# AdaLN-modulated mLSTM attention block followed by a convolutional feed-forward network

A Trainium2 kernel in raw Bass, and a series of changes to it. Each change is traced through the code, then its result is given.

The kernel runs one layer on 256 tokens of width 2048: AdaLN modulation, a gated mLSTM with eight heads, an output projection, and an up-convolve-down feed-forward part. The SP queue streams weights into rings of slots (`m0`, `m1`, `raw`), ACT and the Vector engine split each weight half into `w_hi` and `w_lo`, and the PE multiplies the halves with split activations such as `hm_hi` and `hm_lo` into banks of `ps`. The input projection runs in two passes of 12 strips, the first over 6 of the 16 row tiles and the second over the other 10. The Pool engine makes constants, gate weights, masks and residual adds. Buffers sit at fixed offsets and some share bytes, and every order between engines comes from counted semaphores such as `raw_done`, `half_done`, `hm_made` and `m0_used`.

## The inputs

The reference program's inputs, by name, type and shape:

~~~text
x: float32 [1, 256, 2048]
c: float32 [1, 2048]
l0_w_mod: float32 [2048, 12288]
l0_b_mod: float32 [12288]
l0_w_in: float32 [2048, 6160]
l0_gate_bias: float32 [16]
l0_h_norm: float32 [2048]
l0_w_out: float32 [2048, 2048]
l0_w_up: float32 [2048, 11264]
l0_conv_w: float32 [3, 11264]
l0_conv_b: float32 [11264]
l0_w_down: float32 [5632, 2048]
l1_w_mod: float32 [2048, 12288]
l1_b_mod: float32 [12288]
l1_w_qkv: float32 [2048, 2560]
l1_q_norm: float32 [64]
l1_k_norm: float32 [64]
l1_sinks: float32 [32]
l1_w_out: float32 [2048, 2048]
l1_w_up: float32 [2048, 11264]
l1_conv_w: float32 [3, 11264]
l1_conv_b: float32 [11264]
l1_w_down: float32 [5632, 2048]
~~~

## The kernel

This version passes the check below. Parts that the changes do not touch are left out, as marked.

~~~python
import concourse.bass as bass
from concourse import mybir
from contextlib import ExitStack
def hybrid_mlstm_convffn_adaln_kernel(nc, x_d, c_d, w_mod, b_mod, w_in, gate_bias, h_norm, w_out,
                                      w_up, conv_w, conv_b, w_down, out_d):
    f32 = mybir.dt.float32
    f32r = mybir.dt.float32r
    ALU = mybir.AluOpType
    ACT = mybir.ActivationFunctionType
    ds = bass.ds
    P = 128
    SEQ, D = x_d.shape[1], x_d.shape[2]
    TB = SEQ // P
    KT = D // P
    H = gate_bias.shape[0] // 2
    DV = h_norm.shape[0] // H
    DK = (w_in.shape[1] - 2 * H * DV - 2 * H) // (2 * H)
    F = w_down.shape[0]
    FT = F // P
    COL_K, COL_V, COL_O, COL_G = H * DK, 2 * H * DK, 2 * H * DK + H * DV, 2 * H * DK + 2 * H * DV
    EPS, GATE_CAP = 1e-6, 15.0
    QUARTER = 512
    UNIT = D
    HALF = UNIT // 2
    assert (TB, KT, DK, DV, H) == (2, 16, 128, 256, 8) and FT == 44
    K_FIRST = 6
    PAIRS = (K_FIRST // 2, (KT - K_FIRST) // 2)
    PASS = ([("V", j) for j in range(4)] + [("O", j) for j in range(4)]
            + [("K", 0), ("K", 1), ("Q", 0), ("Q", 1)],
            [("K", 0), ("K", 1), ("Q", 0), ("Q", 1)]
            + [(kind, j) for j in range(4) for kind in "VO"])
    STRIPS = len(PASS[0])
    V_PASS1 = STRIPS * PAIRS[0]
    V_VO = V_PASS1 + 4 * PAIRS[1]
    V_OUT = V_PASS1 + STRIPS * PAIRS[1]
    STRIP_COL = {"K": COL_K, "Q": 0, "V": COL_V, "O": COL_O}
    U_OUT = V_OUT // 2
    CHUNKS = [16, 16, 12]
# ... lines 39 to 43 left out
    N_UNITS = u
    F_TILE = [0, 16, 32]
    OUT_ORDER = [(0, 0), (0, 1), (0, 2), (1, 0), (1, 1), (1, 2), (0, 3), (1, 3)] \
# ... lines 47 to 49 left out
    MOD_ORDER = [C_SC1, C_SH1, C_G1, C_SC2, C_SH2, C_G2]
    M0_COLS, M1_COLS = K_FIRST * P, (KT - K_FIRST) * P
    MODS_ALONE = 2 * KT
    MOD_SLOT = [V_PASS1 + p for p in (5, 7, 8, 10, 12, 13, 15, 17, 18)] \
# ... lines 54 to 57 left out
    MOD_WIDE = 2 * KT
    WIDE_LOADS = KT // 4
    MOD_LOAD = [V_PASS1 + 5, V_PASS1 + 6] + [max(V_PASS1 + 6, p + 11) for p in MOD_SLOT[:MOD_WIDE]] \
        + [V_OUT + 11, V_OUT + 11] + [max(V_OUT + 11, p + 11) for p in MOD_SLOT[MOD_WIDE:-4]]
    E_SCORES, E_PV, E_HT, E_HEAD = 6, 10, 14, 5
    E_GATE = 19
    ROW_KB = (96, 97, 98, 99, 100, 102, 111, 112)
    KQ_TURN = [PAIRS[1] * (s + 1) + 1 for s in range(4)]
    KQ_COPY = [r + 2 for r in KQ_TURN]
    with ExitStack() as ctx:
        def sem(name):
            return ctx.enter_context(nc.semaphore(name))
        KB = 1024
        BASE = (nc.sbuf_base + 63) // 64 * 64
        def place(name, shape, offset, dt=f32):
            return nc.alloc_sbuf_tensor_at(name, shape, dt, offset=BASE + offset)
# ... lines 74 to 95 left out
        V_END = 168 * KB + 4 * H * TB * (DV + 1)
# ... lines 97 to 119 left out
        conv_gate = place("conv_gate", [P, 2, SEQ], 80 * KB)
        conv_val = place("conv_val", [P, 2, SEQ], 82 * KB)
        act_full = place("act_full", [P, 2, SEQ], 84 * KB)
        up_sum = place("up_sum", [P, 2, SEQ], 86 * KB)
        ident = place("ident", [P, P], tail)
        ones = place("ones", [P, P], tail + 512)
        wg_hi = place("wg_hi", [P, 2 * H * KT], tail + 2 * KB, f32r)
        wg_lo = place("wg_lo", [P, 2 * H * KT], tail + 3 * KB, f32r)
        wg_raw = place("wg_raw", [P, KT, 2 * H], tail + 5 * KB)
        F_ROW0 = 8 * H
        m_row = place("m_row", [H, SEQ], tail + 5 * KB)
        ones_row = place("ones_row", [H, SEQ], tail + 4 * KB)
        y_tmp = place("y_tmp", [P, TB, QUARTER], tail + 2 * KB)
        cT = place("cT", [P, KT], tail + 6144)
        hnT = place("hnT", [P, KT], tail + 6208)
# ... lines 135 to 141 left out
        ps = ctx.enter_context(nc.psum_tensor("ps", [P, 8, 512], f32))
        m_rows_d = nc.dram_tensor("m_rows", [H, SEQ], f32, kind="Internal").ap()
        c_in, hn_in, cv_in, gb_in = sem("c_in"), sem("hn_in"), sem("cv_in"), sem("gb_in")
        sp_began = sem("sp_began")
        x_in = [sem(f"x_in{t}") for t in range(TB)]
        wg_in = sem("wg_in")
        consts_made = sem("consts_made")
        pool_step = sem("pool_step")
        m0_in = [sem(f"m0_in{s}") for s in range(8)]
        m0_used, m0_summed = sem("m0_used"), sem("m0_summed")
        m1_in = [sem(f"m1_in{s}") for s in range(3)]
        m1_used = sem("m1_used")
        half_in = [sem(f"half_in{s}") for s in range(8)]
        raw_in = [sem(f"raw_in{s}") for s in range(4)]
        raw_done = sem("raw_done")
        w_hi_made = sem("w_hi_made")
# ... lines 158 to 189 left out
        g_copied = sem("g_copied")
        low_taken, up_made, conv_done = sem("low_taken"), sem("up_made"), sem("conv_done")
        y_taken, y_seeded = sem("y_taken"), sem("y_seeded")
        m_out, v_ones = sem("m_out"), sem("v_ones")
        m_bc_in = [sem(f"m_bc_in{h}") for h in range(H)]
        scores_made = sem("scores_made")
        masked = sem("masked")
        exp_made, probs_made, pv_done = sem("exp_made"), sem("probs_made"), sem("pv_done")
        den_sq_made, h_ss_made, h_ms_made = sem("den_sq_made"), sem("h_ss_made"), sem("h_ms_made")
        h_scale_made = sem("h_scale_made")
        hT_ready, tanh_made, sig_made = sem("hT_ready"), sem("tanh_made"), sem("sig_made")
        gated_made, o_hi_made, o_made = sem("gated_made"), sem("o_hi_made"), sem("o_made")
        y_scaled = sem("y_scaled")
        x_added = sem("x_added")
        conv_base, tap1_made = sem("conv_base"), sem("tap1_made")
        silu_made, act_hi_made, prod_made = sem("silu_made"), sem("act_hi_made"), sem("prod_made")
        pair_done = sem("pair_done")
        out_stored = sem("out_stored")
        RAW0 = 8
        SUM_BANK = (3, 0)
        def m0_adds(i):
            return (1,) if i % 2 == 0 else (0, 1)
        def m0_added(i):
            return sum(len(m0_adds(j)) for j in range(i + 1)), sum(2 - len(m0_adds(j)) for j in range(i + 1))
        def mod_place(k):
            if MOD_WIDE <= k < 3 * KT:
                j = k - MOD_WIDE
                if j % 4 >= 2:
                    return mod_wide[:, j % 2, :], wide_in[j % 2], j // 4 + 1
                return mod_raw[:, j % 2, :], mod_in[j % 2], MOD_WIDE // 2 + j // 4 + 1
            return mod_raw[:, k % 2, :], mod_in[k % 2], k // 2 + 1 - (WIDE_LOADS if k >= 3 * KT else 0)
        def strip_of(vh):
            n = int(vh >= V_PASS1)
            m, kp = divmod(vh - n * V_PASS1, PAIRS[n])
            return n, n * STRIPS + m, n * PAIRS[0] + kp
        def strip_banks(m):
            return 4 + 2 * (m % 2)
# ... lines 227 to 233 left out
        def bank_heads(n, m, b):
            heads = 2 if PASS[n][m - n * STRIPS][0] in "VO" else 4
            return ps[:, strip_banks(m) + b, :].rearrange("p (h d) -> p h d", h=heads)
        def head_at(e, offset):
            h, rest = divmod(e - offset, E_HEAD)
            return h if rest == 0 and 0 <= h < H else None
        def wait_from_1(engine, semaphore, count):
            if count > 0:
                engine.wait_ge(semaphore, count)
        def mod_rows(t):
            return ds(t * P, P)
        def a_src(w, col):
            return w[:, ds(col, P)].rearrange("(k p) n -> p k n", p=P)
        def b_src(w, row, col):
            return w[ds(row, 4 * P), ds(col, QUARTER)].rearrange("(k p) n -> p k n", p=P)
        block = ctx.enter_context(nc.Block())
        @block.sync
        def _(sp):
            def load(use, src, shape_k, plus=0):
                sp.wait_ge(raw_done, plus * 2 + 2 * use + 2)
                sp.sem_inc(sp_began, 1)
                dst = raw[:, use % 4, :].rearrange("p (k n) -> p k n", k=shape_k)
                sp.dma_start(dst, src).then_inc(raw_in[use % 4], 16)
            def load_mod(m, tile, col, plus=0):
                k = m - MODS_ALONE
                dst, landed, _ = mod_place(k)
                if MOD_WIDE + 2 <= k < MOD_WIDE + 4:
                    sp.wait_ge(half_done, V_OUT)
                elif MOD_WIDE + 4 <= k < 3 * KT:
                    sp.wait_ge(mod_done, k - 1)
                else:
                    sp.wait_ge(mod_done, plus + k + 1)
                sp.sem_inc(sp_began, 1)
                sp.dma_start(dst, w_mod[mod_rows(tile), col:col + D]).then_inc(landed, 16)
            def wait_m0(i):
                added, summed = m0_added(i)
                sp.wait_ge(m0_used, added)
                sp.wait_ge(m0_summed, summed)
            def load_m0(i):
                n, rows = i // 8, 2 * (i % 8) * P
                if i >= 8:
                    wait_m0(i - 8)
                sp.dma_start(m0[:, i % 8, :].rearrange("p (j n) -> p j n", j=2),
                             w_mod[rows:rows + 2 * P, MOD_ORDER[n]:MOD_ORDER[n] + M0_COLS]
                             .rearrange("(j p) n -> p j n", p=P)).then_inc(m0_in[i % 8], 16)
            def load_m1(i):
                n, rows = i // KT, (i % KT) * P
                if i < 3:
                    wait_m0((14, 14, 15)[i])
                else:
                    sp.wait_ge(m1_used, i - 2)
                col = MOD_ORDER[n] + M0_COLS
                sp.dma_start(m1[:, i % 3, :], w_mod[rows:rows + P, col:col + M1_COLS])\
                  .then_inc(m1_in[i % 3], 16)
            def load_half(vh):
# ... lines 289 to 293 left out
                else:
                    sp.wait_ge(raw_done, vh + 1)
                sp.dma_start(raw[:, vh // 2 % 4, (vh % 2) * HALF:(vh % 2 + 1) * HALF]
                             .rearrange("p (k n) -> p k n", k=2),
                             w_in[2 * kp * P:2 * (kp + 1) * P, col:col + QUARTER]
                             .rearrange("(k p) n -> p k n", p=P)).then_inc(half_in[vh % 8], 16)
            def load_due_mods(vh):
                for k in range(3 * KT):
                    if MOD_LOAD[k] == vh:
                        if k < 2:
                            sp.wait_ge(m1_used, 2 * KT)
                        load_mod(MODS_ALONE + k, k % KT, MOD_ORDER[2 + k // KT])
            def load_up(n, i, r, plus=0):
                col = 2 * P * i + P * (F_TILE[n] + r // 2) + (F if r % 2 else 0)
                load(U_UP[n] + r, a_src(w_up, col), KT, plus)
# ... lines 309 to 363 left out
            for q in range(4):
                for t in range(TB):
                    sp.wait_ge(x_added, 2 + 2 * (4 + q) + t + 1)
                    sp.dma_start(out_d[0, t * P:(t + 1) * P, q * QUARTER:(q + 1) * QUARTER],
                                 x[:, t, q * QUARTER:(q + 1) * QUARTER]).then_inc(out_stored, 16)
            sp.wait_ge(out_stored, 16 * 4 * TB)
        @block.gpsimd
        def _(pool):
            pool.sem_inc(raw_done, RAW0)
            pool.sem_inc(mod_done, 2)
            pool.sem_inc(y_scaled, 4)
            pool.sem_inc(x_added, 2)
            pool.sem_inc(pair_done, 2)
            nc.gpsimd.memset(ident[:], 0.0).then_inc(pool_step, 1)
            pool.wait_ge(pool_step, 1)
            nc.gpsimd.affine_select(out=ident[:], in_=ident[:], compare_op=ALU.not_equal, fill=1.0,
                                    base=0, pattern=[[-1, P]], channel_multiplier=1)\
                     .then_inc(consts_made, 1)
            nc.gpsimd.memset(ones[:], 1.0).then_inc(consts_made, 1)
            nc.gpsimd.memset(ones_row[:], 1.0).then_inc(consts_made, 1)
            nc.gpsimd.memset(minus_half, -0.5).then_inc(consts_made, 1)
            def clear_acc(n):
                nc.gpsimd.memset(acc[:, n % 2, :], 0.0).then_inc(acc_cleared, 1)
                pool.wait_ge(acc_cleared, n + 1)
                col = MOD_ORDER[n]
                pool.dma_start(acc[0:1, n % 2, :], b_mod[col:col + D].rearrange("(a n) -> a n", a=1))\
                    .then_inc(acc_ready[n % 2], 16)
            pool.wait_ge(sq_made, TB)
            nc.gpsimd.tensor_scalar(ms, ss, 1.0 / D, EPS, ALU.mult, ALU.add).then_inc(ms_made, 1)
            pool.wait_ge(ms_made, 1)
            nc.gpsimd.tensor_tensor(rstd, ms, minus_half, ALU.pow).then_inc(rstd_made, 1)
            pool.wait_ge(colsum_done, 4)
            clear_acc(2)
# ... lines 397 to 401 left out
            for j in range(4):
                src = wg_raw[:, j // 2 * 8:j // 2 * 8 + 8, j % 2 * H:(j % 2 + 1) * H]
                hi = wg_hi[:, j * 8 * H:(j + 1) * 8 * H].rearrange("p (k h) -> p k h", h=H)
                lo = wg_lo[:, j * 8 * H:(j + 1) * 8 * H].rearrange("p (k h) -> p k h", h=H)
                nc.gpsimd.tensor_copy(hi, src).then_inc(wg_hi_made, 1)
                pool.wait_ge(wg_hi_made, j + 1)
                nc.gpsimd.tensor_tensor(lo, src, hi.bitcast(f32), ALU.subtract).then_inc(wg_made, 1)
            def mask(h):
                pool.wait_ge(exp_made, 2 * h + 2)
                own = weights[:].rearrange("p (b t) -> p b t", b=3)[:, 0:3:2, :]
                nc.gpsimd.affine_select(out=own, in_=own, compare_op=ALU.is_ge, fill=0.0, base=0,
                                        pattern=[[0, 2], [1, P]], channel_multiplier=-1)\
                         .then_inc(masked, 1)
            def head(h):
                pool.wait_ge(h_ms_made, 2 * h + 2)
                wait_from_1(pool, gated_made, 2 * h)
                nc.gpsimd.tensor_tensor(h_scale, h_ms, minus_half, ALU.pow).then_inc(h_scale_made, 1)
                pool.wait_ge(tanh_made, h + 1)
                nc.gpsimd.tensor_scalar(o_sig[:], o_sig[:], 0.5, 0.5, ALU.mult, ALU.add)\
                         .then_inc(sig_made, 1)
                if h + 1 < H:
                    mask(h + 1)
            nc.gpsimd.memset(v[:, :, :, DV], 1.0).then_inc(v_ones, 1)
            pool.wait_ge(m_made, 1)
            pool.dma_start(m_rows_d[:, :], m_row[:]).then_inc(m_out, 16)
            pool.wait_ge(m_out, 16)
            for h in range(H):
                pool.dma_start(m_bc[h][:], m_rows_d[h, :].partition_broadcast(P)).then_inc(m_bc_in[h], 16)
            mask(0)
            for h in range(5):
                head(h)
            pool.wait_ge(g_summed, 4)
            clear_acc(4)
            for h in range(5, H):
                head(h)
            def add_y(i):
                for t in range(TB):
                    pool.wait_ge(y_scaled, 4 + 2 * i + t + 1)
                    part = x[:, t, ds(i * QUARTER, QUARTER)]
                    nc.gpsimd.tensor_tensor(part, part, y_tmp[:, t, :], ALU.add).then_inc(x_added, 1)
            for t in range(TB):
                pool.wait_ge(x_in[t], 32)
            nc.gpsimd.memset(ss_quarter[:, :, 4], EPS).then_inc(eps_set, 1)
            with pool.Fori(0, 3) as i:
                add_y(i)
            pool.wait_ge(colsum_done, 10)
            clear_acc(5)
            pool.wait_ge(ss_summed, 1)
            nc.gpsimd.tensor_tensor(rstd, ms, minus_half, ALU.pow).then_inc(rstd_made, 1)
            for n, tiles in enumerate(CHUNKS):
                with pool.Fori(0, tiles // 2) as i:
# ... lines 453 to 465 left out
        def _(act):
# ... lines 467 to 476 left out
            def slot_hi(p):
                wait_from_1(act, half_done, p)
                split_hi(p + 3)
            def first_half(u, plus=0):
                act.wait_ge(half_done, 2 * u + 1 + plus)
                split_hi(2 * u + 4, plus)
            def second_half(u, plus=0):
                act.wait_ge(half_done, 2 * u + 2 + plus)
            def sums_of_squares():
                for t in range(TB):
                    nc.scalar.activation(xn0[:, t, :], x[:, t, :], ACT.Square,
                                         accum_out=ss[:, t:t + 1]).then_inc(sq_made, 1)
# ... lines 489 to 536 left out
            def store_strip(m):
                for b in range(2):
                    nc.scalar.activation(strip_sums(0, m)[b], bank_heads(0, m, b), ACT.Copy)\
                             .then_inc(evac0, 1)
# ... lines 541 to 600 left out
            def copy_g_bc(b, count, bank):
                act.wait_ge(g_summed, count)
                nc.scalar.activation(g_bc[:, b * QUARTER:(b + 1) * QUARTER], ps[:, bank, :],
                                     ACT.Copy).then_inc(g_copied, 1)
            def attend(e):
                if e == 0:
                    act.wait_ge(g_ready, 1)
                    nc.scalar.activation(f_row[:], ps[F_ROW0:F_ROW0 + H, 2, 0:SEQ], ACT.Copy)\
                             .then_inc(f_copied, 1)
                    act.wait_ge(gb_scaled, 1)
                    nc.scalar.activation(th_i[:], ps[0:H, 2, 0:SEQ], ACT.Tanh, bias=gate_b15[:, 0:1],
                                         scale=1.0 / GATE_CAP).then_inc(th_made, 1)
                    act.wait_ge(f_copied, 1)
                    nc.scalar.activation(f_row[:], f_row[:], ACT.Tanh, bias=gate_b15[:, 1:2],
                                         scale=1.0 / GATE_CAP).then_inc(th_made, 1)
                    nc.scalar.preload_act_table_set("natural_log_exp_and_others")
                if e == 1:
                    act.wait_ge(th_made, 2)
                    nc.scalar.activation(f_row[:], f_row[:], ACT.Exp, scale=-GATE_CAP)\
                             .then_inc(ef_made, 1)
                    act.wait_ge(ef_made, 1)
                    act.wait_ge(consts_made, 4)
                    nc.scalar.activation(neg_lf[:], f_row[:], ACT.Ln, bias=ones_row[:, 0:1])\
                             .then_inc(lf_made, 1)
                if e == 2:
                    act.wait_ge(nm_made, 1)
                    nc.scalar.activation(em_row[:], neg_m[:], ACT.Exp).then_inc(em_made, 1)
                if e == 4:
                    nc.scalar.preload_act_table_set("exp_and_others")
                    act.wait_ge(aem_ready, 1)
                    nc.scalar.activation(a_em[:, 0:2, :].rearrange("p a h -> p (a h)"), ps[:, 0, 0:2 * H],
                                         ACT.Copy).then_inc(aem_made, 1)
                    nc.scalar.activation(a_em[:, 2:4, :].rearrange("p a h -> p (a h)"),
                                         ps[:, 0, 2 * H:4 * H], ACT.Square, scale=EPS ** 0.5)\
                             .then_inc(aem_made, 1)
                h = head_at(e, E_PV + 2)
                if h is not None:
# ... lines 638 to 641 left out
                h = head_at(e, E_SCORES + 1)
                if h is not None:
                    if h == 0:
                        act.wait_ge(aem_made, 2)
                    wait_from_1(act, probs_made, h)
                    act.wait_ge(m_bc_in[h], 16)
                    nc.scalar.activation(weights[:, 0:SEQ], m_bc[h][:], ACT.Exp,
                                         bias=a_em[:, 0, h:h + 1], scale=-1.0).then_inc(exp_made, 1)
                    nc.scalar.activation(weights[:, SEQ:SEQ + P], m_bc[h][:, P:SEQ], ACT.Exp,
                                         bias=a_em[:, 1, h:h + 1], scale=-1.0).then_inc(exp_made, 1)
                h = head_at(e, E_PV + 1)
                if h is not None:
                    act.wait_ge(pv_done, h + 1)
                    wait_from_1(act, h_ms_made, 2 * h)
                    nc.scalar.activation(den_sq, ps[:, 2:4, DV], ACT.Square, scale=EPS ** 0.5)\
                             .then_inc(den_sq_made, 1)
# ... lines 658 to 670 left out
                if rest == 0 and 0 <= b < 4:
                    act.wait_ge(exp_made, (4, 8, 10, 12)[b])
                    copy_g_bc(b, b + 1, 1)
            for p in range(V_VO, V_OUT):
# ... lines 675 to 785 left out
        def _(dve):
            def split_lo(v, plus=0):
                if v >= 2 * N_UNITS:
                    return
                dve.wait_ge(w_hi_made, v + 1 + plus)
                nc.vector.tensor_tensor(w_lo[:, v % 4, :],
                                        raw[:, v // 2 % 4, (v % 2) * HALF:(v % 2 + 1) * HALF],
                                        w_hi[:, v % 4, :].bitcast(f32), ALU.subtract)\
                         .then_inc(raw_done, 1)
            def add_mod(m, tile, plus=0):
                chunk, k = m // KT, m - MODS_ALONE
                dve.wait_ge(acc_ready[chunk % 2], 16 * (chunk // 2))
                src, landed, count = mod_place(k)
                dve.wait_ge(landed, 16 * count + 8 * plus)
                dve.wait_ge(mod_done, k + 2 + plus)
                part = acc[:, chunk % 2, :]
                nc.vector.scalar_tensor_tensor(out=part, in0=src,
                                               scalar=cT[:, ds(tile, 1)], in1=part,
                                               op0=ALU.mult, op1=ALU.add).then_inc(mod_done, 1)
            def add_due_mods(p):
                for k in range(3 * KT):
                    if MOD_SLOT[k] == p:
                        add_mod(MODS_ALONE + k, k % KT)
            def add_m0(i):
                n, rt = i // 8, 2 * (i % 8)
                if rt == 0:
                    dve.wait_ge(acc_first[n], 16)
                dve.wait_ge(m0_in[i % 8], 16 * (n + 1))
                part = acc[:, n, 0:M0_COLS]
                for j in m0_adds(i):
                    wait_from_1(dve, m0_used, m0_added(i - 1)[0] + m0_adds(i).index(j))
                    nc.vector.scalar_tensor_tensor(out=part, in0=m0[:, i % 8, j * M0_COLS:(j + 1) * M0_COLS],
                                                   scalar=cT[:, rt + j:rt + j + 1], in1=part,
                                                   op0=ALU.mult, op1=ALU.add).then_inc(m0_used, 1)
            def add_m1(i):
                n = i // KT
                dve.wait_ge(m1_in[i % 3], 16 * (i // 3 + 1))
                wait_from_1(dve, m1_used, i)
                part = acc[:, n, M0_COLS:D]
                nc.vector.scalar_tensor_tensor(out=part, in0=m1[:, i % 3, :],
                                               scalar=cT[:, i % KT:i % KT + 1], in1=part,
                                               op0=ALU.mult, op1=ALU.add).then_inc(m1_used, 1)
            def modulate_lo(n, first, last):
                for k in range(first, last):
                    dve.wait_ge(hm_hi_made, n * KT + k + 1)
                    nc.vector.tensor_scalar(xnT[:, k, :], xnT[:, k, :], scale_p[:, k:k + 1],
                                            shift_p[:, k:k + 1], ALU.mult, ALU.add)\
                             .then_inc(hm_scaled, 1)
                    dve.wait_ge(hm_scaled, n * KT + k + 1)
                    nc.vector.tensor_tensor(hm_lo[:, k, :], xnT[:, k, :],
                                            hm_hi[:, k, :].bitcast(f32), ALU.subtract)\
                             .then_inc(hm_made, 1)
            for n in range(2):
                nc.vector.memset(acc[:, n, :], 0.0).then_inc(acc_cleared, 1)
# ... lines 840 to 843 left out
            for i in range(16):
                add_m0(i)
            split_lo(0)
            split_lo(1)
            dve.wait_ge(sc_made, 2)
            dve.wait_ge(xT_copied, K_FIRST // 2)
            for g in range(K_FIRST // 2):
                modulate_lo(0, 2 * g, 2 * g + 2)
                if g == 1:
                    split_lo(2)
            dve.wait_ge(xT_copied, KT // 2)
            for p in range(V_PASS1):
                split_lo(p + 3)
                if 1 <= p <= 2 * KT:
                    add_m1(p - 1)
                if p >= V_PASS1 - 2:
# ... lines 860 to 866 left out
                if k < KT:
                    modulate_lo(0, k, k + 2)
                add_due_mods(p)
            def attend(e):
                if e == 1:
                    dve.wait_ge(lf_made, 1)
                    dve.wait_ge(consts_made, 4)
                    nc.vector.tensor_tensor_scan(neg_b[:], ones_row[:], neg_lf[:], 0.0, ALU.mult,
                                                 ALU.add).then_inc(b_made, 1)
                    dve.wait_ge(b_made, 1)
                    nc.vector.scalar_tensor_tensor(out=a_row[:], in0=th_i[:], scalar=GATE_CAP,
                                                   in1=neg_b[:], op0=ALU.mult, op1=ALU.add)\
                             .then_inc(a_made, 1)
                    dve.wait_ge(a_made, 1)
                    nc.vector.tensor_tensor_scan(m_row[:], a_row[:], a_row[:], 0.0, ALU.max, ALU.max)\
                             .then_inc(m_made, 1)
                    dve.wait_ge(m_made, 1)
                    nc.vector.tensor_tensor(neg_m[:], neg_b[:], m_row[:], ALU.subtract)\
                             .then_inc(nm_made, 1)
                h = head_at(e, E_SCORES + 2)
                if h is not None:
                    dve.wait_ge(masked, h + 1)
                    dve.wait_ge(scores_made, h + 1)
                    wait_from_1(dve, pv_done, h)
                    nc.vector.scalar_tensor_tensor(out=probs[:], in0=ps[:, 1, 0:SEQ + P],
                                                   scalar=float(DK) ** -0.5, in1=weights[:],
                                                   op0=ALU.mult, op1=ALU.mult).then_inc(probs_made, 1)
                h = head_at(e, E_PV + 2)
                if h is not None:
                    dve.wait_ge(den_sq_made, h + 1)
                    dve.wait_ge(h_ss_made, 2 * h + 2)
                    wait_from_1(dve, h_scale_made, h)
                    for t in range(TB):
                        nc.vector.scalar_tensor_tensor(out=h_ms[:, t:t + 1], in0=den_sq[:, t:t + 1],
                                                       scalar=a_em[:, 2 + t, h:h + 1],
                                                       in1=h_ss[:, t:t + 1], op0=ALU.max, op1=ALU.add)\
                                 .then_inc(h_ms_made, 1)
                h = head_at(e, E_PV + 3)
                if h is not None:
                    dve.wait_ge(h_scale_made, h + 1)
                    dve.wait_ge(sig_made, h + 1)
                    wait_from_1(dve, hT_ready, h)
                    for t in range(TB):
                        nc.vector.scalar_tensor_tensor(out=gated[:, t, :], in0=ps[:, 2 + t, 0:DV],
                                                       scalar=h_scale[:, t:t + 1], in1=o_sig[:, t, :],
                                                       op0=ALU.mult, op1=ALU.mult)\
                                 .then_inc(gated_made, 1)
                h = head_at(e, E_HT + 1)
                if h is not None:
                    dve.wait_ge(o_hi_made, 2 * h + 2)
                    for j in range(2):
                        k = 2 * h + j
                        nc.vector.scalar_tensor_tensor(out=o_lo[:, k * SEQ:(k + 1) * SEQ],
                                                       in0=ps[:, 0, j * SEQ:(j + 1) * SEQ],
                                                       scalar=hnT[:, k:k + 1],
                                                       in1=o_hi[:, k * SEQ:(k + 1) * SEQ].bitcast(f32),
                                                       op0=ALU.mult, op1=ALU.subtract)\
                                 .then_inc(o_made, 1)
# ... lines 925 to 980 left out
            def normalise(k):
                dve.wait_ge(z_made, k + 1)
                nc.vector.tensor_tensor(xnT[:, k, :], xnT[:, k, :], ps[:, 0, 0:SEQ], ALU.mult)\
                         .then_inc(t_made, 1)
# ... lines 985 to 1046 left out
        def _(pe):
            mm = nc.tensor.matmul
            def up_hi(w, v, k, stop=False):
                j = k % (KT // 2)
                both = hm[:, k, :, :].rearrange("p a t -> p (a t)")
                return mm(ps[:, 4 + w % 4, :], w_hi[:, v % 4, j * P:(j + 1) * P], both, start=(k == 0),
                          stop=stop, skip_group_check=True)
            def up_lo(w, v, k, stop=False):
                j = k % (KT // 2)
                return mm(ps[:, 4 + w % 4, 0:SEQ], w_lo[:, v % 4, j * P:(j + 1) * P], hm_hi[:, k, :],
                          start=False, stop=stop, skip_group_check=True)
            def up_unit(u, w, plus=0):
                if w >= 4:
                    pe.wait_ge(up_made, w - 3 + plus // 2)
                v = 2 * u
                pe.wait_ge(raw_done, RAW0 + v + 1 + plus)
                for k in range(KT // 2):
                    up_hi(w, v, k)
                for k in range(KT // 2):
                    last = up_lo(w, v, k)
                last.then_inc(half_done, 1)
                pe.wait_ge(raw_done, RAW0 + v + 2 + plus)
                for k in range(KT // 2, KT):
                    up_lo(w, v + 1, k)
                for k in range(KT // 2, KT):
                    last = up_hi(w, v + 1, k, stop=(k == KT - 1))
                last.then_inc(half_done, 1)
            def b_half(u, half, banks, group, groups, act_hi3, act_lo3, clear=True):
                v = 2 * u + half
                pe.wait_ge(raw_done, RAW0 + v + 1)
                for j in range(2):
                    k = 4 * group + 2 * half + j
                    first, final = k == 0 and clear, k == 4 * groups - 1
                    hi = w_hi[:, v % 4, j * QUARTER:(j + 1) * QUARTER]
                    lo = w_lo[:, v % 4, j * QUARTER:(j + 1) * QUARTER]
                    for t in range(TB):
                        out = ps[:, banks + t, :]
                        s_hi = act_hi3[:, k, t * P:(t + 1) * P]
                        s_lo = act_lo3[:, k, t * P:(t + 1) * P]
                        mm(out, s_hi, hi, start=first, stop=False, skip_group_check=True)
                        mm(out, s_hi, lo, start=False, stop=False, skip_group_check=True)
                        last = mm(out, s_lo, hi, start=False, stop=final, skip_group_check=True)
                last.then_inc(half_done, 1)
            def last_unit(u, banks, k0, act_hi3, act_lo3):
                pe.wait_ge(raw_done, RAW0 + 2 * u + 2)
                for t in range(TB):
                    out = ps[:, banks + t, :]
                    for j in range(4):
# ... lines 1095 to 1101 left out
                        if t and j % 2:
                            last.then_inc(half_done, 1)
                    if t == 0:
                        last.then_inc(y_last, 1)
            def in_half(vh):
                n, m, kp = strip_of(vh)
                bank = strip_banks(m)
                first, final = (0, 2 * PAIRS[0] - 1) if n == 0 else (2 * PAIRS[0], KT - 1)
                if 2 * kp == first and m >= 2:
                    if n == 0:
                        pe.wait_ge(evac0, 2 * (m - 1))
                    else:
                        pe.wait_ge(seeded, 2 * (m - STRIPS + 1))
                if m % STRIPS == 0:
                    pe.wait_ge(hm_made, 2 * kp + 2)
                pe.wait_ge(raw_done, RAW0 + vh + 1)
                for i in range(2):
                    k = 2 * kp + i
                    hi = w_hi[:, vh % 4, i * QUARTER:(i + 1) * QUARTER]
                    lo = w_lo[:, vh % 4, i * QUARTER:(i + 1) * QUARTER]
                    for t in range(TB):
                        out = ps[:, bank + t, :]
                        s_hi = hm_hi[:, k, t * P:(t + 1) * P]
                        s_lo = hm_lo[:, k, t * P:(t + 1) * P]
                        mm(out, s_hi, hi, start=(k == 0), stop=False, skip_group_check=True)
                        mm(out, s_hi, lo, start=False, stop=False, skip_group_check=True)
                        last = mm(out, s_lo, hi, start=False, stop=(k == final),
                                  skip_group_check=True)
                last.then_inc(half_done, 1)
            def transpose_kq(s):
                kind, j = PASS[1][s]
# ... lines 1133 to 1141 left out
            def column_sums(n, bank, first, last_k, start=True):
                for k in range(first, last_k):
                    last = mm(ps[:, bank, k:k + 1], acc[:, n % 2, k * P:(k + 1) * P],
                              ones[:, 0:1], start=start, stop=True, skip_group_check=not start)
                last.then_inc(colsum_done, 1)
            def gate_row(n, b, bank):
                mm(ps[:, bank, :], ones[:], acc[:, n % 2, b * QUARTER:(b + 1) * QUARTER],
                   start=True, stop=True).then_inc(g_summed, 1)
            def transpose_x0():
                pe.wait_ge(xn_made, TB)
                for g in range(KT // 2):
                    wait_from_1(pe, xT_copied, g - 3)
                    for j in range(2):
                        for t in range(TB):
                            k = 2 * g + j
                            last = nc.tensor.transpose(
                                ps[:, 4 + g % 4, j * SEQ + t * P:j * SEQ + (t + 1) * P],
                                xn0[:, t, k * P:(k + 1) * P], ident[:])
                    last.then_inc(xT_ready, 1)
            pe.wait_ge(consts_made, 4)
            pe.wait_ge(silu_c, 1)
            nc.tensor.transpose(ps[:, 0, 0:KT], c_rows[:], ident[0:KT, 0:KT]).then_inc(params_T, 1)
# ... lines 1164 to 1170 left out
            def sum_m0(i):
                n, rt = i // 8, 2 * (i % 8)
                pe.wait_ge(m0_in[i % 8], 16 * (n + 1))
                for k in range(K_FIRST):
                    last = mm(ps[:, SUM_BANK[n], k:k + 1], m0[:, i % 8, k * P:(k + 1) * P],
                              cT[:, rt:rt + 1], start=(rt == 0 and k == 0), stop=False,
                              skip_group_check=True)
                last.then_inc(m0_summed, 1)
            pe.wait_ge(params_made, 1)
            sum_m0(0)
            sum_m0(2)
            transpose_x0()
            for n in range(2):
                for i in range(8 * n + (0 if n else 4), 8 * n + 8, 2):
                    sum_m0(i)
                pe.wait_ge(m0_used, m0_added(8 * n + 7)[0])
                column_sums(n, SUM_BANK[n], 0, K_FIRST, start=False)
            for p in range(V_PASS1):
                in_half(p)
                for n, at in ((0, 24), (1, V_PASS1 - 3)):
# ... lines 1191 to 1202 left out
            pe.wait_ge(wg_made, 4)
            pe.wait_ge(hm_made, KT)
            pe.wait_ge(params_made, 3)
            out = ps[0:F_ROW0 + H, 2, 0:SEQ]
# ... lines 1207 to 1213 left out
            def attend(e):
                if e == 3:
                    pe.wait_ge(em_made, 1)
                    pe.wait_ge(a_made, 1)
                    pe.wait_ge(kqT_copied, 8)
                    for j, row in ((0, a_row), (1, em_row)):
                        for t in range(TB):
                            c0 = (2 * j + t) * H
                            last = mm(ps[:, 0, c0:c0 + H], row[:, t * P:(t + 1) * P], ident[0:H, 0:H],
                                      start=True, stop=True)
                    last.then_inc(aem_ready, 1)
                h = head_at(e, E_HT)
                if h is not None:
                    pe.wait_ge(gated_made, 2 * h + 2)
                    if h == 0:
                        pe.wait_ge(aem_made, 2)
                    else:
                        pe.wait_ge(o_made, 2 * h)
                    for j in range(2):
                        for t in range(TB):
                            last = nc.tensor.transpose(ps[:, 0, j * SEQ + t * P:j * SEQ + (t + 1) * P],
                                                       gated[:, t, j * P:(j + 1) * P], ident[:])
                    last.then_inc(hT_ready, 1)
                h = head_at(e, E_PV)
                if h is not None:
                    pe.wait_ge(probs_made, h + 1)
                    pe.wait_ge(evac1, 2 * (4 + 2 * (h // 2) + 1))
                    wait_from_1(pe, gated_made, 2 * h)
                    if h == 0:
                        pe.wait_ge(v_ones, 1)
                    mm(ps[:, 2, 0:DV + 1], probs[:, 0:P], v[:, h, 0, :], start=True, stop=True)
                    mm(ps[:, 3, 0:DV + 1], probs[:, P:SEQ], v[:, h, 0, :], start=True, stop=False)
                    mm(ps[:, 3, 0:DV + 1], probs[:, SEQ:SEQ + P], v[:, h, 1, :], start=False, stop=True)\
                        .then_inc(pv_done, 1)
                b, rest = divmod(e - E_GATE, E_HEAD)
                if rest == 0 and 0 <= b < 4:
                    pe.wait_ge(mod_done, 2 + KT)
                    pe.wait_ge(probs_made, b + 3)
                    gate_row(2, b, 1)
                h = head_at(e, E_SCORES)
                if h is not None:
                    if h == 0:
                        pe.wait_ge(kqT_copied, 8)
                    wait_from_1(pe, probs_made, h)
                    if 3 <= h <= 6:
                        pe.wait_ge(g_copied, h - 2)
                    mm(ps[:, 1, 0:SEQ], kq[:, h, 0:P], kq[:, H + h, :], start=True, stop=True)
                    mm(ps[:, 1, SEQ:SEQ + P], kq[:, h, P:SEQ], kq[:, H + h, P:SEQ], start=True, stop=True)\
                        .then_inc(scores_made, 1)
# ... lines 1263 to 1315 left out
            def first_up_units(u):
                pe.wait_ge(raw_done, RAW0 + 2 * u + 3)
                for k in range(KT):
                    pe.wait_ge(hm_made, KT + k + 1)
                    if k == KT // 2:
                        pe.wait_ge(raw_done, RAW0 + 2 * u + 4)
                    for r in range(2):
                        up_hi(r, 2 * (u + r) + k // (KT // 2), k)
                    for r in range(2):
                        last = up_lo(r, 2 * (u + r) + k // (KT // 2), k, stop=(k == KT - 1))
                        if r == 0 and k in (KT // 2 - 1, KT - 1):
                            last.then_inc(half_done, 1)
                last.then_inc(half_done, 2)
            act_hi3 = act_hi[:].rearrange("p (k t) -> p k t", k=16)
            act_lo3 = act_lo[:].rearrange("p (k t) -> p k t", k=16)
            first_up_units(U_UP[0])
# ... lines 1332 to 1357 left out
_INS = ["x", "c", "l0_w_mod", "l0_b_mod", "l0_w_in", "l0_gate_bias", "l0_h_norm", "l0_w_out",
        "l0_w_up", "l0_conv_w", "l0_conv_b", "l0_w_down"]
def kernel(**inputs):
# ... lines 1361 to 1366 left out
    for name in _INS:
        a = _np.ascontiguousarray(inputs[name])
        arrays[f"in_{name}_dram"] = a
        args.append(nc.dram_tensor(f"in_{name}_dram", a.shape, _mybir.dt.from_np(a.dtype),
                                   kind="ExternalInput").ap())
    shape = inputs["x"].shape
    args.append(nc.dram_tensor("out_0_dram", shape, _mybir.dt.float32, kind="ExternalOutput").ap())
# ... lines 1374 to 1377 left out
~~~

## The check

Each version is built for the chip and then run in the instruction-level simulator with its race detector on. The run must end, and the outputs must be finite and agree with the reference within bounds. A version can fail by a data race (a PSUM bank conflict among them), a semaphore race, a deadlock, NaN or inf, wrong values, a read of memory that it has not written, or a refusal by the build. The simulator fills memory that was never written with NaN and refuses most reads of bytes that still belong to an earlier tile.

## Change 1, to the kernel above

~~~diff
--- before.py
+++ after.py
@@ -125,6 +125,7 @@
         ones = place("ones", [P, P], tail + 512)
         wg_hi = place("wg_hi", [P, 2 * H * KT], tail + 2 * KB, f32r)
         wg_lo = place("wg_lo", [P, 2 * H * KT], tail + 3 * KB, f32r)
+        hm_first = place("hm_first", [P, 2, SEQ], tail + 2 * KB)
         wg_raw = place("wg_raw", [P, KT, 2 * H], tail + 5 * KB)
         F_ROW0 = 8 * H
         m_row = place("m_row", [H, SEQ], tail + 5 * KB)
@@ -148,6 +149,7 @@
         consts_made = sem("consts_made")
         pool_step = sem("pool_step")
         m0_in = [sem(f"m0_in{s}") for s in range(8)]
+        m0_last = sem("m0_last")
         m0_used, m0_summed = sem("m0_used"), sem("m0_summed")
         m1_in = [sem(f"m1_in{s}") for s in range(3)]
         m1_used = sem("m1_used")
@@ -273,6 +275,13 @@
                 n, rows = i // 8, 2 * (i % 8) * P
                 if i >= 8:
                     wait_m0(i - 8)
+                if i == 15:
+                    for j in range(2):
+                        sp.dma_start(m0[:, i % 8, j * M0_COLS:(j + 1) * M0_COLS],
+                                     w_mod[rows + j * P:rows + (j + 1) * P,
+                                           MOD_ORDER[n]:MOD_ORDER[n] + M0_COLS])\
+                          .then_inc(m0_last if j else m0_in[i % 8], 16)
+                    return
                 sp.dma_start(m0[:, i % 8, :].rearrange("p (j n) -> p j n", j=2),
                              w_mod[rows:rows + 2 * P, MOD_ORDER[n]:MOD_ORDER[n] + M0_COLS]
                              .rearrange("(j p) n -> p j n", p=P)).then_inc(m0_in[i % 8], 16)
@@ -813,6 +822,8 @@
                 dve.wait_ge(m0_in[i % 8], 16 * (n + 1))
                 part = acc[:, n, 0:M0_COLS]
                 for j in m0_adds(i):
+                    if i == 15 and j == 1:
+                        dve.wait_ge(m0_last, 16)
                     wait_from_1(dve, m0_used, m0_added(i - 1)[0] + m0_adds(i).index(j))
                     nc.vector.scalar_tensor_tensor(out=part, in0=m0[:, i % 8, j * M0_COLS:(j + 1) * M0_COLS],
                                                    scalar=cT[:, rt + j:rt + j + 1], in1=part,
@@ -1112,11 +1123,11 @@
                         pe.wait_ge(evac0, 2 * (m - 1))
                     else:
                         pe.wait_ge(seeded, 2 * (m - STRIPS + 1))
-                if m % STRIPS == 0:
-                    pe.wait_ge(hm_made, 2 * kp + 2)
                 pe.wait_ge(raw_done, RAW0 + vh + 1)
                 for i in range(2):
                     k = 2 * kp + i
+                    if m % STRIPS == 0:
+                        pe.wait_ge(hm_made, k + 1)
                     hi = w_hi[:, vh % 4, i * QUARTER:(i + 1) * QUARTER]
                     lo = w_lo[:, vh % 4, i * QUARTER:(i + 1) * QUARTER]
                     for t in range(TB):
~~~

The change splits the last `m0` load into two DMAs, the second counted on a new `m0_last`, waits for `hm_made` per `k` in `in_half`, and places an unused `hm_first`. Two things are to be checked: whether every reader of the last `m0` slot waits for the half it reads, and whether `hm_made` at `k + 1` covers `hm_hi` and `hm_lo` for that `k`.

`load_m0(15)` uses slot 7. Its first DMA takes `m0_in[7]` from 16 to 32 and its second takes `m0_last` to 16. `m0_adds(15)` is `(0, 1)`: the add for `j` = 0 reads columns 0 to 767 behind `dve.wait_ge(m0_in[i % 8], 16 * (n + 1))`, which is 32, and the add for `j` = 1 reads the other 768 columns behind `dve.wait_ge(m0_last, 16)`. The PE calls `sum_m0` for even `i` only, so it never reads slot 7. Each half has its own semaphore and its reader waits for the full count.

`modulate_lo` raises `hm_made` once per tile, in rising `k`, on the subtraction that writes `hm_lo[:, k, :]`. That subtraction stands behind `dve.wait_ge(hm_hi_made, n * KT + k + 1)`. A count of `k + 1` therefore covers both tensors for tile `k`. The first strip asks for 1 to 6 and strip 12 for 7 to 16, and the value at `i` = 1 equals the old `2 * kp + 2`. No instruction names `hm_first`.

Verdict: it passes the check.

Result: the version passed the check.

## Change 2, to the kernel above

~~~diff
--- before.py
+++ after.py
@@ -125,6 +125,7 @@
         ones = place("ones", [P, P], tail + 512)
         wg_hi = place("wg_hi", [P, 2 * H * KT], tail + 2 * KB, f32r)
         wg_lo = place("wg_lo", [P, 2 * H * KT], tail + 3 * KB, f32r)
+        hm_first = place("hm_first", [P, 2, SEQ], tail + 2 * KB)
         wg_raw = place("wg_raw", [P, KT, 2 * H], tail + 5 * KB)
         F_ROW0 = 8 * H
         m_row = place("m_row", [H, SEQ], tail + 5 * KB)
@@ -207,8 +208,9 @@
         out_stored = sem("out_stored")
         RAW0 = 8
         SUM_BANK = (3, 0)
+        BY_PE = (0, 2, 4, 6, 8, 10, 12, 15)
         def m0_adds(i):
-            return (1,) if i % 2 == 0 else (0, 1)
+            return (1,) if i in BY_PE else (0, 1)
         def m0_added(i):
             return sum(len(m0_adds(j)) for j in range(i + 1)), sum(2 - len(m0_adds(j)) for j in range(i + 1))
         def mod_place(k):
@@ -1112,11 +1114,11 @@
                         pe.wait_ge(evac0, 2 * (m - 1))
                     else:
                         pe.wait_ge(seeded, 2 * (m - STRIPS + 1))
-                if m % STRIPS == 0:
-                    pe.wait_ge(hm_made, 2 * kp + 2)
                 pe.wait_ge(raw_done, RAW0 + vh + 1)
                 for i in range(2):
                     k = 2 * kp + i
+                    if m % STRIPS == 0:
+                        pe.wait_ge(hm_made, k + 1)
                     hi = w_hi[:, vh % 4, i * QUARTER:(i + 1) * QUARTER]
                     lo = w_lo[:, vh % 4, i * QUARTER:(i + 1) * QUARTER]
                     for t in range(TB):
@@ -1181,7 +1183,7 @@
             sum_m0(2)
             transpose_x0()
             for n in range(2):
-                for i in range(8 * n + (0 if n else 4), 8 * n + 8, 2):
+                for i in BY_PE[4:] if n else BY_PE[2:4]:
                     sum_m0(i)
                 pe.wait_ge(m0_used, m0_added(8 * n + 7)[0])
                 column_sums(n, SUM_BANK[n], 0, K_FIRST, start=False)
~~~

The change lists the PE's `m0` loads in `BY_PE`, with 15 in place of 14, waits for `hm_made` per `k` in `in_half`, and places an unused `hm_first`. Two things are to be checked: whether `m0_adds` and `sum_m0` together count each row tile exactly once, and whether `wait_m0` keeps `load_m1` from overwriting `m0` bytes still to be read.

`sum_m0(i)` reads columns 0 to 767 of its slot, the tile `j` = 0. For each `i` in `BY_PE`, `m0_adds` gives `(1,)`, so the Vector engine adds only `j` = 1; for every other `i` it adds both. The PE calls are 0 and 2, then `BY_PE[2:4]`, which is 4 and 6, then `BY_PE[4:]`, which is 8, 10, 12 and 15. These are the eight members of `BY_PE`, so each of the 32 tiles counts once. The loads with `rt == 0`, 0 and 8, still come first in their banks and carry `start`.

`m0_added(14)` is now 23 adds and 7 sums. The sums run in the order 0, 2, 4, 6, 8, 10, 12, 15, so 7 means that load 12 is summed, and 23 means that every add through load 14 is done. Slots 0 to 6 are then fully read, exactly the slots that the kernel above has free at this wait, where both adds of slot 7 may still follow. `load_m1(2)` asks for 24 and 8, which cover slot 7.

Verdict: it passes the check.

Result: the version passed the check.

## Change 3, to the kernel above

~~~diff
--- before.py
+++ after.py
@@ -1058,19 +1058,14 @@
             def up_unit(u, w, plus=0):
                 if w >= 4:
                     pe.wait_ge(up_made, w - 3 + plus // 2)
-                v = 2 * u
-                pe.wait_ge(raw_done, RAW0 + v + 1 + plus)
-                for k in range(KT // 2):
-                    up_hi(w, v, k)
-                for k in range(KT // 2):
-                    last = up_lo(w, v, k)
-                last.then_inc(half_done, 1)
-                pe.wait_ge(raw_done, RAW0 + v + 2 + plus)
-                for k in range(KT // 2, KT):
-                    up_lo(w, v + 1, k)
-                for k in range(KT // 2, KT):
-                    last = up_hi(w, v + 1, k, stop=(k == KT - 1))
-                last.then_inc(half_done, 1)
+                for half in range(2):
+                    v = 2 * u + half
+                    pe.wait_ge(raw_done, RAW0 + v + 1 + plus)
+                    for j in range(KT // 2):
+                        up_hi(w, v, half * KT // 2 + j)
+                    for j in range(KT // 2):
+                        last = up_lo(w, v, half * KT // 2 + j)
+                    last.then_inc(half_done, 1)
             def b_half(u, half, banks, group, groups, act_hi3, act_lo3, clear=True):
                 v = 2 * u + half
                 pe.wait_ge(raw_done, RAW0 + v + 1)
@@ -1322,7 +1317,7 @@
                     for r in range(2):
                         up_hi(r, 2 * (u + r) + k // (KT // 2), k)
                     for r in range(2):
-                        last = up_lo(r, 2 * (u + r) + k // (KT // 2), k, stop=(k == KT - 1))
+                        last = up_lo(r, 2 * (u + r) + k // (KT // 2), k)
                         if r == 0 and k in (KT // 2 - 1, KT - 1):
                             last.then_inc(half_done, 1)
                 last.then_inc(half_done, 2)
~~~

The change rewrites `up_unit` as a loop over two halves, each running `up_hi` before `up_lo`, and drops `stop` from the last matmuls there and in `first_up_units`. Two things are to be checked: whether each bank of `ps` may be read with no closing `stop`, and whether each `half_done` increment follows the last reads of that half's `w_hi` and `w_lo`.

All matmuls of `up_hi` and `up_lo` pass `skip_group_check=True`. The first, `up_hi` with `k` = 0, has `start` and writes all 512 columns of its bank, and the others add to it; `half * KT // 2 + j` gives `k` = 0 to 7 and then 8 to 15, so the same 32 products are summed. The Trainium skill, in "PSUM — Partial Sum Buffer", says that the last-matmul flag acts like no flag and that a synchronised read of a partial sum is allowed. Dropping `stop` changes no bit and no value, in `first_up_units` too.

In each half the eight `up_hi` calls read `w_hi[:, v % 4]` and the eight `up_lo` calls read `w_lo[:, v % 4]`. `last` is the final `up_lo`, and it carries the increment. The Trainium skill's "TensorE: Matmul & The Clock Gate" states that matmuls complete in program order, so all 16 are done when `half_done` rises. `first_half` waits for `2 * u + 1` before `split_hi(2 * u + 4)` refills the same slot. The count per unit stays 2.

Verdict: it passes the check.

Result: the version passed the check.

## Change 4, on top of change 1

~~~diff
--- before.py
+++ after.py
@@ -858,10 +858,16 @@
             split_lo(1)
             dve.wait_ge(sc_made, 2)
             dve.wait_ge(xT_copied, K_FIRST // 2)
-            for g in range(K_FIRST // 2):
-                modulate_lo(0, 2 * g, 2 * g + 2)
-                if g == 1:
-                    split_lo(2)
+            for k in range(2):
+                nc.vector.tensor_scalar(hm_first[:, k, :], xnT[:, k, :], scale_p[:, k:k + 1],
+                                        shift_p[:, k:k + 1], ALU.mult, ALU.add).then_inc(hm_scaled, 1)
+                dve.wait_ge(hm_scaled, k + 1)
+                dve.wait_ge(hm_hi_made, k + 1)
+                nc.vector.tensor_tensor(hm_lo[:, k, :], hm_first[:, k, :], hm_hi[:, k, :].bitcast(f32),
+                                        ALU.subtract).then_inc(hm_made, 1)
+            modulate_lo(0, 2, 4)
+            split_lo(2)
+            modulate_lo(0, 4, K_FIRST)
             dve.wait_ge(xT_copied, KT // 2)
             for p in range(V_PASS1):
                 split_lo(p + 3)
~~~

The change writes the first two modulated tiles to `hm_first` instead of in place in `xnT`, and waits for `hm_hi_made` only before each subtraction. Two things are to be checked: whether `wg_hi` and `wg_lo`, which share bytes with `hm_first`, are written only after its last read, and whether no later reader needs modulated values in those two tiles of `xnT`.

`hm_first` spans `tail + 2 * KB` to `tail + 4 * KB`, the bytes of `wg_hi` and `wg_lo`. Its last read is the subtraction for `k` = 1, which raises `hm_made` to 2. `in_half(0)` waits for `hm_made` at 1 and then 2. Two `column_sums` calls stand ahead of `for p in range(V_PASS1)`; the next two belong to `for n, at in ((0, 24), (1, V_PASS1 - 3)):`, behind `in_half(0)` in the PE's program. The Pool passes `pool.wait_ge(colsum_done, 4)` before `nc.gpsimd.tensor_copy(hi, src)`, so both tensors are written after that last read.

In the version it starts from, the scaled value left in `xnT` is used by the subtraction on the next line, which now reads `hm_first`. `in_half` reads `hm_hi` and `hm_lo`, `up_hi` reads `hm`, and `normalise` touches a tile of `xnT` only behind `z_made`. As `xnT` is only read here, scaling need not wait for `hm_hi_made`; the subtraction still waits for it and for `hm_scaled`. The two tiles leave `hm_scaled` at 2, and `modulate_lo(0, 2, 4)` continues with 3.

Verdict: it passes the check.

Result: the version passed the check.

## Change 5, on top of change 2

~~~diff
--- before.py
+++ after.py
@@ -849,10 +849,17 @@
             split_lo(1)
             dve.wait_ge(sc_made, 2)
             dve.wait_ge(xT_copied, K_FIRST // 2)
-            for g in range(K_FIRST // 2):
-                modulate_lo(0, 2 * g, 2 * g + 2)
-                if g == 1:
-                    split_lo(2)
+            for k in range(2):
+                nc.vector.tensor_scalar(hm_first[:, k, :], xnT[:, k, :], scale_p[:, k:k + 1],
+                                        shift_p[:, k:k + 1], ALU.mult, ALU.add).then_inc(hm_scaled, 1)
+            for k in range(2):
+                dve.wait_ge(hm_scaled, k + 1)
+                dve.wait_ge(hm_hi_made, k + 1)
+                nc.vector.tensor_tensor(hm_lo[:, k, :], hm_first[:, k, :], hm_hi[:, k, :].bitcast(f32),
+                                        ALU.subtract).then_inc(hm_made, 1)
+            modulate_lo(0, 2, 4)
+            split_lo(2)
+            modulate_lo(0, 4, K_FIRST)
             dve.wait_ge(xT_copied, KT // 2)
             for p in range(V_PASS1):
                 split_lo(p + 3)
~~~

The change scales the first two tiles into `hm_first` in one loop and subtracts `hm_hi` from them in a second. Two things are to be checked: whether `hm_scaled` and `hm_hi_made` order each subtraction after both of its inputs, and whether writes to `wg_hi` and `wg_lo` come after the last read of `hm_first`.

The first loop runs two `tensor_scalar` instructions that raise `hm_scaled` to 1 and then 2; the Vector queue is first in, first out. In the second loop the subtraction for `k` waits for `hm_scaled` at `k + 1`, so its tile of `hm_first` is written, and for `hm_hi_made` at `k + 1`, so `hm_hi[:, k, :]` is written. The scaling reads `xnT` and writes elsewhere, so it may overlap a read of the same tile by the engine that makes `hm_hi`. `modulate_lo(0, 2, 4)` then asks for 3 and 4 on both semaphores.

`hm_first` fills 2 KB from `tail + 2 * KB`, which are `wg_hi` and `wg_lo`. Its last read raises `hm_made` to 2, and `in_half(0)` waits for that count at `k` = 1. The Pool writes `wg_hi` only after `pool.wait_ge(colsum_done, 4)`. Two of those four increments come ahead of `for p in range(V_PASS1)`, and the other two come from the line with `(0, 24), (1, V_PASS1 - 3)`, which follows `in_half(p)` in the PE's order. The chain orders both writes after the read.

Verdict: it passes the check.

Result: the version passed the check.

## Change 6, to the kernel above

This one passes the check and is taken as given; a later change starts from it.

~~~diff
--- before.py
+++ after.py
@@ -22,6 +22,7 @@
     QUARTER = 512
     UNIT = D
     HALF = UNIT // 2
+    MASKED = 1e4
     assert (TB, KT, DK, DV, H) == (2, 16, 128, 256, 8) and FT == 44
     K_FIRST = 6
     PAIRS = (K_FIRST // 2, (KT - K_FIRST) // 2)
@@ -123,6 +124,7 @@
         up_sum = place("up_sum", [P, 2, SEQ], 86 * KB)
         ident = place("ident", [P, P], tail)
         ones = place("ones", [P, P], tail + 512)
+        mask = place("mask", [P, SEQ], tail + KB)
         wg_hi = place("wg_hi", [P, 2 * H * KT], tail + 2 * KB, f32r)
         wg_lo = place("wg_lo", [P, 2 * H * KT], tail + 3 * KB, f32r)
         wg_raw = place("wg_raw", [P, KT, 2 * H], tail + 5 * KB)
~~~

## Change 7, on top of change 6

~~~diff
--- before.py
+++ after.py
@@ -195,7 +195,7 @@
         m_out, v_ones = sem("m_out"), sem("v_ones")
         m_bc_in = [sem(f"m_bc_in{h}") for h in range(H)]
         scores_made = sem("scores_made")
-        masked = sem("masked")
+        gaps_made = sem("gaps_made")
         exp_made, probs_made, pv_done = sem("exp_made"), sem("probs_made"), sem("pv_done")
         den_sq_made, h_ss_made, h_ms_made = sem("den_sq_made"), sem("h_ss_made"), sem("h_ms_made")
         h_scale_made = sem("h_scale_made")
@@ -377,12 +377,15 @@
             pool.sem_inc(x_added, 2)
             pool.sem_inc(pair_done, 2)
             nc.gpsimd.memset(ident[:], 0.0).then_inc(pool_step, 1)
-            pool.wait_ge(pool_step, 1)
+            nc.gpsimd.memset(mask[:], 0.0).then_inc(pool_step, 1)
+            pool.wait_ge(pool_step, 2)
             nc.gpsimd.affine_select(out=ident[:], in_=ident[:], compare_op=ALU.not_equal, fill=1.0,
                                     base=0, pattern=[[-1, P]], channel_multiplier=1)\
                      .then_inc(consts_made, 1)
+            nc.gpsimd.affine_select(out=mask[:, 0:P], in_=mask[:, 0:P], compare_op=ALU.is_ge,
+                                    fill=MASKED, base=0, pattern=[[1, P]], channel_multiplier=-1)\
+                     .then_inc(consts_made, 1)
             nc.gpsimd.memset(ones[:], 1.0).then_inc(consts_made, 1)
-            nc.gpsimd.memset(ones_row[:], 1.0).then_inc(consts_made, 1)
             nc.gpsimd.memset(minus_half, -0.5).then_inc(consts_made, 1)
             def clear_acc(n):
                 nc.gpsimd.memset(acc[:, n % 2, :], 0.0).then_inc(acc_cleared, 1)
@@ -408,12 +411,6 @@
                 nc.gpsimd.tensor_copy(hi, src).then_inc(wg_hi_made, 1)
                 pool.wait_ge(wg_hi_made, j + 1)
                 nc.gpsimd.tensor_tensor(lo, src, hi.bitcast(f32), ALU.subtract).then_inc(wg_made, 1)
-            def mask(h):
-                pool.wait_ge(exp_made, 2 * h + 2)
-                own = weights[:].rearrange("p (b t) -> p b t", b=3)[:, 0:3:2, :]
-                nc.gpsimd.affine_select(out=own, in_=own, compare_op=ALU.is_ge, fill=0.0, base=0,
-                                        pattern=[[0, 2], [1, P]], channel_multiplier=-1)\
-                         .then_inc(masked, 1)
             def head(h):
                 pool.wait_ge(h_ms_made, 2 * h + 2)
                 wait_from_1(pool, gated_made, 2 * h)
@@ -421,15 +418,14 @@
                 pool.wait_ge(tanh_made, h + 1)
                 nc.gpsimd.tensor_scalar(o_sig[:], o_sig[:], 0.5, 0.5, ALU.mult, ALU.add)\
                          .then_inc(sig_made, 1)
-                if h + 1 < H:
-                    mask(h + 1)
             nc.gpsimd.memset(v[:, :, :, DV], 1.0).then_inc(v_ones, 1)
+            pool.wait_ge(g_ready, 1)
+            nc.gpsimd.memset(ones_row[:], 1.0).then_inc(consts_made, 1)
             pool.wait_ge(m_made, 1)
             pool.dma_start(m_rows_d[:, :], m_row[:]).then_inc(m_out, 16)
             pool.wait_ge(m_out, 16)
             for h in range(H):
                 pool.dma_start(m_bc[h][:], m_rows_d[h, :].partition_broadcast(P)).then_inc(m_bc_in[h], 16)
-            mask(0)
             for h in range(5):
                 head(h)
             pool.wait_ge(g_summed, 4)
@@ -621,7 +617,7 @@
                     nc.scalar.activation(f_row[:], f_row[:], ACT.Exp, scale=-GATE_CAP)\
                              .then_inc(ef_made, 1)
                     act.wait_ge(ef_made, 1)
-                    act.wait_ge(consts_made, 4)
+                    act.wait_ge(consts_made, 5)
                     nc.scalar.activation(neg_lf[:], f_row[:], ACT.Ln, bias=ones_row[:, 0:1])\
                              .then_inc(lf_made, 1)
                 if e == 2:
@@ -647,10 +643,11 @@
                         act.wait_ge(aem_made, 2)
                     wait_from_1(act, probs_made, h)
                     act.wait_ge(m_bc_in[h], 16)
-                    nc.scalar.activation(weights[:, 0:SEQ], m_bc[h][:], ACT.Exp,
+                    nc.scalar.activation(weights[:, P:SEQ], m_bc[h][:, P:SEQ], ACT.Exp,
                                          bias=a_em[:, 0, h:h + 1], scale=-1.0).then_inc(exp_made, 1)
-                    nc.scalar.activation(weights[:, SEQ:SEQ + P], m_bc[h][:, P:SEQ], ACT.Exp,
-                                         bias=a_em[:, 1, h:h + 1], scale=-1.0).then_inc(exp_made, 1)
+                    act.wait_ge(gaps_made, 2 * h + 2)
+                    own = weights[:].rearrange("p (b t) -> p b t", b=3)[:, 0:3:2, :]
+                    nc.scalar.activation(own, own, ACT.Exp, scale=-1.0).then_inc(exp_made, 1)
                 h = head_at(e, E_PV + 1)
                 if h is not None:
                     act.wait_ge(pv_done, h + 1)
@@ -872,7 +869,7 @@
             def attend(e):
                 if e == 1:
                     dve.wait_ge(lf_made, 1)
-                    dve.wait_ge(consts_made, 4)
+                    dve.wait_ge(consts_made, 5)
                     nc.vector.tensor_tensor_scan(neg_b[:], ones_row[:], neg_lf[:], 0.0, ALU.mult,
                                                  ALU.add).then_inc(b_made, 1)
                     dve.wait_ge(b_made, 1)
@@ -885,9 +882,23 @@
                     dve.wait_ge(m_made, 1)
                     nc.vector.tensor_tensor(neg_m[:], neg_b[:], m_row[:], ALU.subtract)\
                              .then_inc(nm_made, 1)
+                h = head_at(e, E_SCORES + 1)
+                if h is not None:
+                    if h == 0:
+                        dve.wait_ge(aem_made, 2)
+                    dve.wait_ge(m_bc_in[h], 16)
+                    wait_from_1(dve, probs_made, h)
+                    nc.vector.scalar_tensor_tensor(out=weights[:, 0:P], in0=m_bc[h][:, 0:P],
+                                                   scalar=a_em[:, 0, h:h + 1], in1=mask[:, 0:P],
+                                                   op0=ALU.subtract, op1=ALU.max)\
+                             .then_inc(gaps_made, 1)
+                    nc.vector.scalar_tensor_tensor(out=weights[:, SEQ:SEQ + P], in0=m_bc[h][:, P:SEQ],
+                                                   scalar=a_em[:, 1, h:h + 1], in1=mask[:, 0:P],
+                                                   op0=ALU.subtract, op1=ALU.max)\
+                             .then_inc(gaps_made, 1)
                 h = head_at(e, E_SCORES + 2)
                 if h is not None:
-                    dve.wait_ge(masked, h + 1)
+                    dve.wait_ge(exp_made, 2 * h + 2)
                     dve.wait_ge(scores_made, h + 1)
                     wait_from_1(dve, pv_done, h)
                     nc.vector.scalar_tensor_tensor(out=probs[:], in0=ps[:, 1, 0:SEQ + P],
~~~

The change replaces the Pool's per-head masking by a `max` against a constant `mask` on the Vector engine before the exponential, and moves the `ones_row` memset later. Two things are to be checked: whether `gaps_made`, `exp_made` and `probs_made` order all accesses to `weights`, and whether the `consts_made` thresholds cover the constants each engine reads, without a circular wait.

For head `h` the Vector engine waits for `probs_made` at `h`, writes columns 0 to 127 and 256 to 383 of `weights`, and brings `gaps_made` to `2 * h + 2`. ACT waits for the same `probs_made`, writes columns 128 to 255, waits for `gaps_made`, and exponentiates the outer blocks in place, bringing `exp_made` to `2 * h + 2`. The product into `probs` waits for that and raises `probs_made`, so all accesses are ordered. `mask` holds 1e4 where column is below partition and 0 elsewhere. `m_row` is a running maximum, so a kept gap is at least 0 and passes `max` unchanged; a masked one gives exp(-1e4), which is 0.

The first four `consts_made` increments are `ident`, `mask`, `ones` and `minus_half`; the PE waits for 4. `ones_row` is the fifth, and ACT and the Vector engine wait for 5, the latter at `e == 1`, ahead of reading `mask` at `e` = 7. The fifth needs `g_ready`, which ACT already awaits at `e == 0`, and the Vector engine's wait follows `lf_made`. No circle closes.

Verdict: it passes the check.

Result: the version passed the check.

## Change 8, on top of change 5

~~~diff
--- before.py
+++ after.py
@@ -1124,8 +1124,6 @@
                 pe.wait_ge(raw_done, RAW0 + vh + 1)
                 for i in range(2):
                     k = 2 * kp + i
-                    if m % STRIPS == 0:
-                        pe.wait_ge(hm_made, k + 1)
                     hi = w_hi[:, vh % 4, i * QUARTER:(i + 1) * QUARTER]
                     lo = w_lo[:, vh % 4, i * QUARTER:(i + 1) * QUARTER]
                     for t in range(TB):
~~~

The change removes the per-`k` wait for `hm_made` from `in_half`. Two things are to be checked: whether `raw_done` or another wait orders the first strip's matmuls in the first pass after the writes of `hm_hi` and `hm_lo`, and whether the first strip of the second pass is likewise ordered after the tiles it reads.

The Pool starts `raw_done` at `RAW0`, which is 8, and `split_lo(0)` raises it to 9. `in_half(0)` asks for `RAW0 + vh + 1`, which is 9. On the Vector engine `split_lo(0)` and `split_lo(1)` stand ahead of `dve.wait_ge(sc_made, 2)`, the scaling into `hm_first` and the subtraction that writes `hm_lo[:, 0, :]`. So `raw_done` reaches 9 before any tile of `hm_lo` is written. The PE's previous wait is for `m0_used` at 24, raised by `add_m0(15)`, which is earlier still.

After `column_sums` of `n` = 1 the PE therefore enters `in_half(0)` with `hm_made` at 0. Its first matmul reads `hm_hi[:, 0, 0:P]` and its third reads `hm_lo[:, 0, 0:P]`, while the Vector engine still has `split_lo(1)`, two scalings and its wait for `hm_hi_made` ahead of it.

In strip 12 the waits left in `in_half` are `seeded` and `raw_done`. The PE reaches that strip 36 halves later, so the first strip decides: it reads tiles of `hm` before they are written.

Verdict: it reads memory that it has not written, or goes out of bounds.

Result: the version read memory that it had not written, or went out of bounds.

~~~text
RuntimeError: Attempt to read data for sbuf tensor hm_66 (id: 23) accessed memory that's uninitialized
~~~

## Change 9, to the kernel above

~~~diff
--- before.py
+++ after.py
@@ -1112,8 +1112,6 @@
                         pe.wait_ge(evac0, 2 * (m - 1))
                     else:
                         pe.wait_ge(seeded, 2 * (m - STRIPS + 1))
-                if m % STRIPS == 0:
-                    pe.wait_ge(hm_made, 2 * kp + 2)
                 pe.wait_ge(raw_done, RAW0 + vh + 1)
                 for i in range(2):
                     k = 2 * kp + i
~~~

The change removes the wait for `hm_made` that `in_half` makes in the first strip of each pass. Two things are to be checked: whether the first strip of the second pass reads `hm_hi` and `hm_lo` only after they are made, and whether the `raw_done` wait gives the first strip of the first pass the same order.

In strip 12, the first of the second pass, `in_half` asks for `seeded` at 2 when `2 * kp == first`, and for `raw_done` at 45 when `vh` is 36. With the removed line gone, it makes no wait on `hm_made` there. The PE comes to this strip only after all 36 halves of the first pass, so the first strip is met first.

`in_half(0)` asks for `RAW0 + vh + 1`, which is 9. The Pool gives `RAW0` = 8 at the start and `split_lo(0)` gives the ninth. The Vector engine runs `split_lo(0)` and `split_lo(1)` before `dve.wait_ge(sc_made, 2)` and before `modulate_lo(0, 2 * g, 2 * g + 2)`, so a count of 9 is reached with `hm_made` at 0.

The PE's last earlier wait is for `m0_used` at 24, from `add_m0(15)`, which also precedes modulation. Its first matmul reads `hm_hi[:, 0, 0:P]` and its third reads `hm_lo[:, 0, 0:P]`, while the Vector engine has yet to pass `split_lo(1)`, `sc_made`, `xT_copied` and `hm_hi_made`. The strip reads tiles of `hm` that nothing has written.

Verdict: it reads memory that it has not written, or goes out of bounds.

Result: the version read memory that it had not written, or went out of bounds.

~~~text
RuntimeError: Attempt to read data for sbuf tensor hm_66 (id: 23) accessed memory that's uninitialized
~~~
